# A change to a kernel

A Trainium2 kernel in raw Bass. Each change is traced through the code before it is run; then its result is given, and at the end why.

## The inputs

From the reference program:

~~~python
D_MODEL = 1024
BATCH = 1
SEQ = 256
DEPTH = 1
CHUNK = 64
EPS = 1e-6
GLA_HEADS = 4
GLA_DK = 128
GLA_DV = 128
GLA_LOWRANK = 16
GLA_TAU = 16.0
GLA_QK = GLA_HEADS * GLA_DK
GLA_V = GLA_HEADS * GLA_DV
SGU_GROUPS = 4
SGU_GROUP_DIM = 128
SGU_BLOCK = 128
SGU_W = SGU_GROUPS * SGU_GROUP_DIM
PEER_HEADS = 8
PEER_DKEY = 256
PEER_NKEYS = 128
PEER_TOPK = 16
PEER_EXPERTS = PEER_NKEYS * PEER_NKEYS
PEER_TOKEN_BLOCK = 128
IN_COLS = (GLA_QK, GLA_QK, GLA_V, GLA_V, GLA_LOWRANK, SGU_W, SGU_W, D_MODEL, D_MODEL)
IN_WIDTH = sum(IN_COLS)
GRID_W = 64
CTX_LEN = 256
RET_HEADS = 4
RET_DK = 256
RET_DV = 512
RET_CHUNK = 128
FOURIER_GROUPS = 4
FOURIER_DG = 256
D_FF = 2816
ROPE_BASE = 10000.0
N_MOD = 9
RET_QK = RET_HEADS * RET_DK
RET_V = RET_HEADS * RET_DV
FOURIER_W = FOURIER_GROUPS * FOURIER_DG
IN_COLS_2 = 2 * RET_QK + 2 * RET_V + FOURIER_W + 2 * D_MODEL
_drawn_inputs = setup_inputs
def setup_inputs(seed=0):
    out = dict(first_inputs(seed))
    for name, value in second_inputs(seed + 1).items():
        if name != "x":
            out[name + "_2"] = value
    return out
def setup_inputs(seed=0):
    import zlib
    import numpy as np
    out = dict(_drawn_inputs(seed))
    spreads = {}
    factors = {'gla_norm_g': 3.865,
     'sgu_ln_g': 6.014,
     'sgu_ln_b': 6.093,
     'sgu_b': 3.85,
     'final_g': 2.771,
     'c_ctx_2': 3.789,
     'b_ada_2': 3.154,
     'norm_ffn1_2': 8.0,
     'norm_mix_2': 8.0,
     'ret_gn_w_2': 25.823,
     'norm_ffn2_2': 31.095,
     'norm_final_2': 8.103}
    for name, (base, spread) in spreads.items():
        noise = np.random.default_rng([zlib.crc32(name.encode()), seed]).standard_normal(out[name].shape)
        drawn = base * np.exp(spread * noise) if base else spread * noise
        out[name] = __import__('jax').numpy.asarray(drawn.astype(out[name].dtype))
    for name, factor in factors.items():
        out[name] = (out[name] * factor).astype(out[name].dtype)
    return out
~~~

## The kernel

This version passes the check below. Parts that the changes do not touch are left out, as marked.

~~~python
import concourse.bass as bass
from concourse import mybir
from contextlib import ExitStack
F32 = mybir.dt.float32
F32R = mybir.dt.float32r
U32 = mybir.dt.uint32
ACT = mybir.ActivationFunctionType
ALU = mybir.AluOpType
AXX = mybir.AxisListType.X
P = 128
D = 1024
KB = D // P
T = 256
TT = T // P
EPS = 1e-6
HEADS = 4
CHUNK = 64
NCK = T // CHUNK
TAU = 16.0
PEER_HEADS, TOPK, NKEYS = 8, 16, 128
SLOTS = PEER_HEADS * TOPK
NEG = -3.0e38
FF = 2816 // P
# ... lines 24 to 33 stand in the diff
    ("feat", 28),
# ... lines 35 to 42 stand in the diff
    ("four", 8),
# ... lines 44 to 47 left out
C0, _n = {}, 0
for _name, _count in ORDER:
    C0[_name] = _n
    _n += _count
NCH = _n
# ... lines 53 to 58 left out
NCOLS = _n
# ... lines 60 to 66 stand in the diff
    def __init__(self, eng, sem, spacer=None):
        self.eng, self.sem, self.spacer, self.n, self.it, self.per = eng, sem, spacer, 0, None, 0
    def link(self, ins):
        self.n += 1
        ins.then_inc(self.sem, 1)
        self.eng.wait_ge(self.sem, at(self.n, self.per, self.it))
    def apart(self):
        self.eng.sem_inc(self.spacer, 1)
    def begin(self, it, per):
        self.it, self.per, self.start = it, per, self.n
# ... lines 77 to 79 left out
        self.it, self.per = None, 0
# ... lines 81 to 86 left out
def build(nc, a, out):
    ctx = ExitStack()
    with ctx:
        s = Sems(nc, ctx)
        base = 16512
        place = [0]
        def sb(name, shape, offset=None, dt=F32):
            size = 4
            for d in shape[1:]:
                size *= d
            if offset is None:
                offset = place[0]
            place[0] = offset + (size + 31) // 32 * 32
            return nc.alloc_sbuf_tensor_at(name, shape, dt, offset=base + offset)
        RAW = sb("RAW", [P, 4, 1024], 0)
        WH = sb("WH", [P, 4, 1024], dt=F32R)
        WL = sb("WL", [P, 4, 1024], dt=F32R)
        H = sb("H", [P, KB, T])
        XH = sb("XH", [P, KB, T], dt=F32R)
        XL = sb("XL", [P, KB, T], dt=F32R)
        AHP = place[0]
        AH = sb("AH", [P, 2, T], dt=F32R)
        AL = sb("AL", [P, 2, T], dt=F32R)
        REG = place[0]
        G = sb("G", [P, NKEYS, T])
        CL = sb("CL", [P, NCOLS])
        MOD = sb("MOD", [P, MODB, 2])
# ... lines 114 to 120 stand in the diff
        CS = sb("CS", [P, KB, 32])
        SELM = sb("SELM", [P, 2])
# ... lines 123 to 127 left out
        ALR = sb("ALR", [32, T])
# ... lines 129 to 143 left out
        LNG = sb("LNG", [P, 512])
        LNB = sb("LNB", [P, 512])
        ST6 = sb("ST6", [P, TT, 6])
        MV = sb("MV", [P, TT, 2])
        TMPM = sb("TMPM", [P, 2, T])
# ... lines 149 to 156 stand in the diff
        ML = sb("ML", [P, KB, T], dt=F32R)
        SC = sb("SC", [P, 16, TT, NKEYS], REG)
# ... lines 159 to 167 left out
        VAL = sb("VAL", [P, TT, PEER_HEADS, TOPK])
# ... lines 169 to 172 left out
        EQ = sb("EQ", [P, PEER_HEADS, TOPK, TOPK])
# ... lines 174 to 186 stand in the diff
        HX = sb("HX", [P, KB, 2 * T], 57344)
        XH2 = sb("XH2", [P, KB * 2 * T], REG, dt=F32R)
# ... lines 189 to 193 left out
        HT = sb("HT", [P, 2, 2 * T])
# ... lines 195 to 201 stand in the diff
        R3 = place[0]
# ... lines 203 to 229 left out
        ps = ctx.enter_context(nc.psum_tensor("ps", [P, 8, 512], F32))
# ... lines 231 to 237 left out
        landed = [s[f"raw_landed{j}"] for j in range(4)]
        hi_ready = s["hi_ready"]
        lo_ready = s["lo_ready"]
        chunk_done = s["chunk_done"]
        ring_evac = s["ring_evac"]
        ADA, ADA_END = C0["ada"], C0["ada"] + MODB
        def split_index(c):
            return c if c < ADA else c - MODB
        U_ALR, U_FEAT = 3, 4
# ... lines 247 to 253 stand in the diff
        block = ctx.enter_context(nc.Block())
        @block.sync
        def _(sp):
            def load(slot, c, count=0):
                sp.dma_start(RAW[:, slot, :], a["wstream"][c]).then_inc(landed[slot], 16)
            sp.dma_start(H[:, :, :], a["xT"]).then_inc(s["x_landed"], 16)
            sp.dma_start(CL[:, :], a["cols"]).then_inc(s["cols_landed"], 16)
            for c in range(4):
# ... lines 262 to 285 stand in the diff
                sp.dma_start(out[:, k, :], HX[:, k, 0:T]).then_inc(s["out_written"], 16)
# ... lines 287 to 306 stand in the diff
            pool.dma_start(IDENT2[:, :], a["ident"]).then_inc(s["tables_landed"], 16)
            pool.wait_ge(s["norm_out"], (N_FINAL + 1) * KB)
            pool.dma_start(DIST[:, :, :, :], a["dist"]).then_inc(s["tables_landed"], 16)
            pool.wait_ge(chunk_done, C0["heads"])
# ... lines 311 to 316 left out
        def _(act):
            step = Tally(act, s["act_step"])
            def split_hi(c, it=None, n=0):
                slot = c % 4
                act.wait_ge(landed[slot], at(16 * (c // 4 + 1), 4 * n, it))
                if c >= 4:
                    act.wait_ge(chunk_done, at(c - 3, n, it))
                act.activation(WH[:, slot, :], RAW[:, slot, :], ACT.Copy).then_inc(hi_ready, 1)
# ... lines 325 to 337 left out
            def norm(n, src, tmp, rms, xh, ready, shift=None):
# ... lines 339 to 342 left out
                if xh is not None:
# ... lines 344 to 350 stand in the diff
            split_hi(1)
# ... lines 352 to 354 left out
            for c in range(0, 13):
                split_hi(c + 2)
                if c in (4, 8, 12):
                    n = c // 4 - 1
                    act.wait_ge(chunk_done, c + 1)
                    act.activation((KT, VT, SV)[n][:, :, :], ps[:, 4 + 2 * (n % 2):6 + 2 * (n % 2), :],
                                   (ACT.Copy, ACT.Copy, ACT.Gelu_apprx_tanh)[n]).then_inc(s["tok_ready"], 1)
# ... lines 362 to 413 left out
            def scores(i, j, it):
                act.wait_ge(s["scores_ready"], at(j + 5, 4, it) if it is not None else i + 5)
                dst = SC[:, bass.ds(it * 4 + j, 1), :, :] if it is not None else SC[:, i:i + 1, :, :]
                act.activation(dst, ps[:, 4 + j, 0:2 * P].rearrange("p (o a k) -> p o a k", o=1, a=TT),
                               ACT.Copy).then_inc(s["sc_ready"], 1)
            act.sem_inc(s["sc_ready"], 4)
            with act.Fori(0, 3) as it:
# ... lines 421 to 424 left out
                        scores(None, j - 1, it)
# ... lines 426 to 438 stand in the diff
            act.activation(CS[:, :, 0:2], CS2[:, :, :], ACT.Silu).then_inc(s["cs_ready"], 1)
# ... lines 440 to 489 stand in the diff
            with act.Fori(0, (CTX_E - 2) // 4) as it:
# ... lines 491 to 497 stand in the diff
                    act.wait_ge(s["ctx_early"], 16)
# ... lines 499 to 501 left out
                    norm_root(N_CTX1, RMS5[:, C_])
# ... lines 503 to 517 stand in the diff
                    if ahead:
                        split_hi(c + 2, it, 4)
                        split_hi(c + 3, it, 4)
                    act.wait_ge(chunk_done, at(c + 1, 4, it))
# ... lines 522 to 525 left out
                    act.activation(dst, HT[:, f, 0:width].unsqueeze(1), ACT.Copy).then_inc(s["ffn_hi"], 1)
# ... lines 527 to 626 left out
        def _(dve):
            step = Tally(dve, s["dve_step"], s["dve_spacer"])
            def split_lo(c, it=None, n=0):
                slot = c % 4
                dve.wait_ge(hi_ready, at(split_index(c) + 1, n, it))
                dve.tensor_tensor(WL[:, slot, :], RAW[:, slot, :], WH[:, slot, :].bitcast(F32),
                                  ALU.subtract).then_inc(lo_ready, 1)
# ... lines 634 to 658 left out
            norm(N_GLA, H, TMP8, RMS[:, :], XH, XL, lambda k: col("norm1", k))
# ... lines 660 to 666 stand in the diff
                if (round_, j) == (0, 1):
# ... lines 668 to 674 left out
                elif (round_, j) == (0, 3):
                    dve.wait_ge(s["ln_ready"], 1)
                    dve.scalar_tensor_tensor(LOGA[:, :, :], ps[:, 4:6, :], 0.0, LG1[:, :, :], ALU.min,
                                             ALU.subtract).then_inc(s["loga_ready"], 1)
# ... lines 679 to 762 left out
            def top(part, first, heads, sc):
# ... lines 764 to 802 left out
                else:
# ... lines 804 to 816 left out
                    for u in range(heads):
                        h = bass.ds(first + u, 1)
                        dve.tensor_copy(VAL[:, :, h, :], CV[:, u, :, :].unsqueeze(2))
                        ins = dve.tensor_copy(CIU[:, :, h, :], CI[:, u, :, :].unsqueeze(2))
# ... lines 821 to 833 stand in the diff
                step.begin(it, 11)
# ... lines 835 to 857 left out
            dve.wait_ge(s["val_exp"], 1)
# ... lines 859 to 863 left out
            ins.then_inc(s["sel_ready"], 1)
            dve.wait_ge(s["lgd_ready"], 1)
            dve.scalar_tensor_tensor(LGD[:, 3, :], LGD[:, 0, :], 0.0, LGD[:, 2, :], ALU.min,
# ... lines 867 to 886 stand in the diff
                                         CL[:, COLS[name]:COLS[name] + KB].unsqueeze(2).to_broadcast([P, KB, 2]),
# ... lines 888 to 913 stand in the diff
            with dve.Fori(0, (CTX_E - 2) // 4) as it:
# ... lines 915 to 921 stand in the diff
# ... lines 922 to 925 left out
# ... lines 926 to 944 stand in the diff
# ... lines 945 to 947 left out
                    dve.wait_ge(chunk_done, at(c + 2, 4, it))
                    dve.wait_ge(s["ffn_silu"], at(n * FF + i0 + f + 1, 2, it))
                    dve.tensor_tensor(HT[:, f, 0:width], TA[:, f, 0:width], ps[:, 2 * f + 1, 0:width],
                                      ALU.mult).then_inc(s["ffn_prod"], 1)
                    dve.wait_ge(s["ffn_hi"], at(n * FF + i0 + f + 1, 2, it))
                    b = slice(i0 + f, i0 + f + 1) if it is None else bass.ds(it * 2 + (i0 + f), 1)
                    dve.tensor_tensor(HIDL[:, b, 0:width], HT[:, f, 0:width].unsqueeze(1),
                                      HIDH[:, b, 0:width].bitcast(F32), ALU.subtract).then_inc(s["ffn_lo"], 1)
# ... lines 956 to 1085 left out
        def _(pe):
            def split_ready(c, it=None, n=0):
                pe.wait_ge(lo_ready, at(split_index(c) + 1, n, it))
            def bank_free(u, it=None, n=4):
                if u >= 4:
                    pe.wait_ge(ring_evac, at(u - 3, n, it))
            def product(dst, wh, wl, xh, xl, start, stop, check=True):
                pe.matmul(dst, wh, xh, start=start, stop=False, skip_group_check=not check)
                pe.matmul(dst, wh, xl, start=False, stop=False, skip_group_check=not check)
                return pe.matmul(dst, wl, xh, start=False, stop=stop, skip_group_check=not check)
            def feature_chunk(c, dst, xh, xl, it=None, n=0, k0=0, start=True, stop=True, norm=None, parts=None,
                              done=True):
                split_ready(c, it, n)
                slot = c % 4
                for k in range(KB):
                    if norm is not None:
                        pe.wait_ge(s["norm_lo"], SPLIT_NORM[norm] * KB + k + 1)
                    if parts is not None:
                        pe.wait_ge(parts, k + 1)
                    w = slice(k * P, k * P + P)
                    ins = product(dst, WH[:, slot, w], WL[:, slot, w], xh[:, k0 + k, :], xl[:, k0 + k, :],
                                  start and k == 0, stop and k == KB - 1)
                if done:
                    ins.then_inc(chunk_done, 1)
            def token_chunk(c, part, bank, tiles, xh, xl, it=None, n=0):
# ... lines 1111 to 1121 left out
                ins.then_inc(chunk_done, 1)
            def norm_sum(n, tmp):
                for k in range(KB):
# ... lines 1125 to 1131 stand in the diff
                n, part = divmod(c - 1, 4)
# ... lines 1133 to 1135 left out
            pe.wait_ge(ring_evac, U_FEAT)
            def glu(round_):
                if round_ == 0:
                    pe.wait_ge(s["const_landed"], 16 * 12)
# ... lines 1140 to 1162 left out
                elif round_ == 4:
                    pe.wait_ge(s["state_ready"], 1)
                    for h in range(HEADS):
                        for c in range(NCK):
                            t0 = (h % 2) * T + c * CHUNK
# ... lines 1168 to 1174 left out
                    ins.then_inc(s["og_sum"], 1)
# ... lines 1176 to 1182 stand in the diff
                            dst = ps[:, 4 + g // 2, t0:t0 + P]
# ... lines 1184 to 1203 left out
            with pe.Fori(0, 2) as it:
                for j in range(4):
                    bank_free(U_WOUT + j, it)
                    feature_chunk(C0["wout"] + j, ps[:, (U_WOUT + j) % 4, 0:T], XH, XL, it, 4,
                                  parts=None if j else s["m_lo"])
            norm_sum(N_PEER, TMP8)
            def scores(j, it):
                pe.wait_ge(ring_evac, at(U_WQ + j + 1, 4, it))
# ... lines 1212 to 1216 left out
            pe.sem_inc(s["scores_ready"], 4)
            with pe.Fori(0, 4) as it:
                for j in range(4):
                    bank_free(U_WQ + j, it)
                    feature_chunk(C0["wq"] + j, ps[:, (U_WQ + j) % 4, 0:T], XH, XL, it, 4, norm=None if j else N_PEER)
# ... lines 1222 to 1306 stand in the diff
                    w = slice(k * P, k * P + P)
                    product(ps[:, j, C_], WH[:, (C0["up1"] + j) % 4, w], WL[:, (C0["up1"] + j) % 4, w],
                            XH2_16[:, k, C_], XL2_16[:, k, C_], k == 0, k == KB - 1)
# ... lines 1310 to 1315 stand in the diff
            context_up(2)
            context_up(3)
            def ffn(n, upc, downc, width, xh, xl):
# ... lines 1319 to 1328 left out
                def hidden(c, k, it=None, step_=4, first=False, last=False):
                    split_ready(c, it, step_)
                    kk = slice(k, k + 1) if it is None else bass.ds(it * 4 + k, 1)
# ... lines 1332 to 1446 left out
def lay_out(x):
# ... lines 1448 to 1451 left out
    def tokens(w):
        return w.reshape(4, 2, P, 512).transpose(0, 2, 1, 3).reshape(4, P, 1024)
# ... lines 1454 to 1457 left out
    parts = [features(np.concatenate([alr, np.zeros((D, P - 16), alr.dtype)], axis=1))]
    parts += [tokens(k), tokens(v), tokens(sv)]
# ... lines 1460 to 1471 stand in the diff
    def ffn(w13, w2):
# ... lines 1473 to 1496 left out
    row, column = (np.arange(T) // 64).astype(np.float32), (np.arange(T) % 64).astype(np.float32)
# ... lines 1498 to 1501 left out
    sidx = np.arange(P)
    same = sidx[:, None] // CHUNK == sidx[None, :] // CHUNK
    f = np.float32
    out = {
# ... lines 1506 to 1512 left out
        "lng": np.repeat(x["sgu_ln_g"], P, axis=0), "lnb": np.repeat(x["sgu_ln_b"], P, axis=0),
# ... lines 1514 to 1522 stand in the diff
        "rope": np.stack([np.cos(ang), np.sin(ang)], axis=1).astype(f),
# ... lines 1524 to 1542 left out
~~~

## The check

Each version is built for the chip and then run in the instruction-level simulator with its race detector on. The run must end, and the outputs must be finite and agree with the reference within bounds. A version can fail by a data race, a semaphore race, a deadlock, NaN or inf, wrong values, a read of memory that it has not written, or a refusal by the build. The simulator fills memory that was never written with NaN and refuses most reads of bytes that still belong to an earlier tile.

## Change 1, to the kernel above

~~~diff
--- before.py
+++ after.py
@@ -24,10 +24,11 @@
 RH, RV = 4, 512
 N_MOD = 9
 MODB = N_MOD * KB
-ADA1 = 10
-ADA2 = MODB // 4 - ADA1
-ADA_EXP = 6
-UNITS = T // 8 // ADA2
+PRE = 32
+PRE_ROW = NKEYS - PRE
+NE = NKEYS - PRE
+UNITS = T // 8
+ADA_UNITS = UNITS - 2
 ORDER = [
     ("alr", 1),
     ("tok", 12),
@@ -35,8 +36,9 @@
     ("branch", 8),
     ("wout", 8),
     ("wq", 16),
+    ("pre", PRE),
     ("ada", MODB),
-    ("peer", 256),
+    ("peer", 256 - PRE),
     ("up1", 2 * FF), ("down1", FF),
     ("heads", 12 * RH),
     ("gates", 16),
@@ -60,7 +62,9 @@
 N_GLA, N_PEER, N_CTX1, N_FINAL, N_FFN1, N_MIX, N_CTXMIX, N_FFN2, N_LAST = range(9)
 SPLIT_NORM = {n: i for i, n in enumerate((N_GLA, N_PEER, N_CTX1, N_FFN1, N_MIX, N_CTXMIX, N_FFN2))}
 NORM_BANK = (4, 4, 3, 4, 4, 0, 4, 4, 0)
-CTX_E = 118
+CTX_E = NE - 10
+def ada_through(n):
+    return min(MODB, (n + 1) * MODB // ADA_UNITS)
 def at(first, step, it):
     return first if it is None else it * step + first
 class Tally:
@@ -114,7 +118,7 @@
         SCG = sb("SCG", [P, 3, KB, 2])
         GH = sb("GH", [P, 2, KB, 2])
         ONES = sb("ONES", [P, P])
-        ZR = sb("ZR", [P, P])
+        IDP = sb("IDP", [P, P])
         EPSC = sb("EPSC", [P, 1])
         LGD = sb("LGD", [P, 4, 8])
         CS2 = sb("CS2", [P, KB, 2])
@@ -149,8 +153,7 @@
         MG = sb("MG", [P, KB, T])
         KEEP = REG + 131072 - 8192
         assert place[0] <= KEEP
-        IDENT = sb("IDENT", [P, P], KEEP)
-        K12T = sb("K12T", [P, 2, P])
+        K12T = sb("K12T", [P, 2, P], KEEP)
         QT = sb("QT", [P, 4, T])
         assert place[0] <= REG + 131072
         MH = sb("MH", [P, KB, T], REG + 28672, dt=F32R)
@@ -174,13 +177,10 @@
         SEL = sb("SEL", [P, 3, TT, PEER_HEADS, TOPK])
         GSUM = sb("GSUM", [P, TT, PEER_HEADS])
         IOTA16 = sb("IOTA16", [P, TOPK])
-        assert place[0] <= REG + 58368
-        MROW = sb("MROW", [P, ADA1 * 512], REG + 58368)
-        assert place[0] <= KEEP
-        OJ = sb("OJ", [P, 2, 8, P], 16384)
-        OI = sb("OI", [P, 2, 8, P])
-        MROW2 = sb("MROW2", [P, ADA2 * 512])
-        assert place[0] <= 49152
+        assert place[0] <= REG + PRE_ROW * 1024
+        OJ = [sb("OJ0", [P, 8, P], 16384 + 3 * 4096), sb("OJ1", [P, 8, P], 16384)]
+        OI = [sb("OI0", [P, 8, P], 32768 + 3 * 4096), sb("OI1", [P, 8, P], 32768)]
+        MROW = sb("MROW", [P, 2, 512], 32768 + 2 * 4096)
         SLT = sb("SLT", [P, 3, T], AHP)
         IOTA = sb("IOTA", [P, P])
         assert place[0] <= REG
@@ -195,7 +195,8 @@
         TMP16 = sb("TMP16", [P, KB, 2 * T], R2)
         RMS5 = sb("RMS5", [P, 2 * T])
         CTX = sb("CTX", [P, KB, T])
-        assert place[0] <= REG + 65536
+        POUT = sb("POUT", [P, TT, D], REG + 102400)
+        assert place[0] <= REG + 131072
         YRH = sb("YRH", [P, 16, T], R2, dt=F32R)
         YRL = sb("YRL", [P, 16, T], dt=F32R)
         GS = sb("GS", [P, 16, T])
@@ -247,7 +248,8 @@
         U_BRANCH = U_FEAT + 28
         U_WOUT = U_BRANCH + 8
         U_WQ = U_WOUT + 8
-        U_GATES = U_WQ + 16
+        U_PRE = U_WQ + 16
+        U_GATES = U_PRE + PRE
         U_PROJ = U_GATES + 16
         U_WOUT2 = U_PROJ + 8
         U_END = U_WOUT2 + 8
@@ -262,24 +264,24 @@
                 load(c, c)
             for dst, name in ((WA2[:, :], "wa2b"), (UM[:, :], "umat"),
                               (BONES[:, :], "bones"), (WST[:, :, :], "wsT"), (BS[:, :], "bs"),
-                              (LNG[:, :], "lng"), (LNB[:, :], "lnb"), (IDENT[:, :], "ident"),
+                              (LNG[:, :], "lng"), (LNB[:, :], "lnb"), (SELM[:, :], "selm"),
                               (K12T[:, :, :], "k12T"), (CS2[:, :, :], "cT"), (LGD[:, 0, :], "decays"),
-                              (SELM[:, :], "selm")):
+                              (IDP[:, :], "ident")):
                 sp.dma_start(dst, a[name]).then_inc(s["const_landed"], 16)
-            with sp.Fori(0, 18) as it:
+            with sp.Fori(0, ADA // 4) as it:
                 for j in range(4):
                     sp.wait_ge(lo_ready, at(j + 1, 4, it))
                     load(j, it * 4 + (j + 4))
-            sp.wait_ge(lo_ready, 73)
-            load(0, 76)
+            sp.wait_ge(lo_ready, ADA)
+            load(0, ADA + 3)
             with sp.Fori(0, MODB // 4) as it:
                 for j in range(4):
-                    sp.wait_ge(chunk_done, at(74 + j, 4, it))
-                    load((77 + j) % 4, it * 4 + (77 + j))
-            with sp.Fori(0, (NCH - 149) // 4) as it:
-                for j in range(4):
-                    sp.wait_ge(lo_ready, at(149 + j - 3 - MODB, 4, it))
-                    load((149 + j) % 4, it * 4 + (149 + j))
+                    sp.wait_ge(chunk_done, at(ADA + 1 + j, 4, it))
+                    load((ADA + 4 + j) % 4, it * 4 + (ADA + 4 + j))
+            with sp.Fori(0, (NCH - ADA_END - 4) // 4) as it:
+                for j in range(4):
+                    sp.wait_ge(lo_ready, at(ADA_END + 4 + j - 3 - MODB, 4, it))
+                    load((ADA_END + 4 + j) % 4, it * 4 + (ADA_END + 4 + j))
             for half in range(2):
                 k = slice(half * KB // 2, half * KB // 2 + KB // 2)
                 sp.wait_ge(s["norm_out"], 8 * KB + k.stop)
@@ -287,20 +289,23 @@
             sp.wait_ge(s["out_written"], 32)
         @block.gpsimd
         def _(pool):
-            for n, (dst, value) in enumerate(((ONES, 1.0), (ZR, 0.0), (EPSC, EPS), (ALR, 1.0))):
+            for n, (dst, value) in enumerate(((ONES, 1.0), (EPSC, EPS), (ALR, 1.0))):
                 pool.memset(dst[:, :], value).then_inc(s["pool_consts"], 1)
                 pool.wait_ge(s["pool_consts"], n + 1)
             pool.wait_ge(s["const_landed"], 16 * 12)
             pool.memset(WST[64:128, :, 0:64], 0.0).then_inc(s["pool_consts"], 1)
-            pool.wait_ge(s["pool_consts"], 5)
-            pool.memset(CS[:, :, :], 0.0).then_inc(s["cs_zeroed"], 1)
             pool.wait_ge(ring_evac, U_WOUT)
             pool.iota(IOTA16[:, :], [[1, TOPK]], 0, 0, allow_small_or_imprecise_dtypes=True).then_inc(s["iota_ready"], 1)
             pool.wait_ge(s["iota_ready"], 1)
-            pool.wait_ge(chunk_done, ADA)
             pool.iota(IOTA[:, :], [[1, P]], 0, 0, allow_small_or_imprecise_dtypes=True).then_inc(s["iota_ready"], 1)
-            pool.wait_ge(s["iota_ready"], 2)
-            pool.wait_ge(chunk_done, C0["peer"] + 3 + 2 * 63 + 1)
+            pool.wait_ge(s["pool_consts"], 4)
+            pool.memset(CS[:, :, :], 0.0).then_inc(s["cs_zeroed"], 1)
+            pool.wait_ge(lo_ready, C0["wq"] + 2)
+            for c in range(C0["wq"] + 2, ADA):
+                pool.wait_ge(hi_ready, c + 1)
+                pool.tensor_tensor(WL[:, c % 4, :], RAW[:, c % 4, :], WH[:, c % 4, :].bitcast(F32),
+                                   ALU.subtract).then_inc(lo_ready, 1)
+            pool.wait_ge(chunk_done, C0["peer"] + PRE + 3 + 2 * 63 + 1)
             pool.dma_start(CTX[:, :, :], a["ctxT"]).then_inc(s["ctx_early"], 16)
             pool.wait_ge(chunk_done, C0["up1"])
             pool.dma_start(HX[:, :, T:2 * T], a["ctxT"]).then_inc(s["ctx_landed"], 16)
@@ -344,7 +349,7 @@
                     for k in range(KB):
                         norm_round(n, k, tmp, xh, shift)
             act.wait_ge(s["x_landed"], 16)
-            act.wait_ge(s["pool_consts"], 4)
+            act.wait_ge(s["pool_consts"], 3)
             for k in range(KB):
                 norm_square(N_GLA, k, H, TMP8)
             split_hi(0)
@@ -426,13 +431,13 @@
                 scores(None, 3, it)
             for j in range(4):
                 c = C0["wq"] + 12 + j
-                if c + 2 < ADA:
-                    split_hi(c + 2)
+                split_hi(c + 2)
                 act.wait_ge(chunk_done, c + 1)
                 act.wait_ge(s["scores_ready"], 13 + j)
                 act.activation(QT[:, j, :], ps[:, (U_WQ + j) % 4, 0:T], ACT.Copy).then_inc(ring_evac, 1)
                 if j:
                     scores(11 + j, j - 1, None)
+            split_hi(C0["pre"] + 2)
             scores(15, 3, None)
             act.wait_ge(s["const_landed"], 16 * 12)
             act.wait_ge(s["cs_zeroed"], 1)
@@ -440,50 +445,71 @@
             step.link(act.activation(LGD[:, 1, :], LGD[:, 0, :], ACT.Abs))
             step.link(act.activation(LGD[:, 1, :], LGD[:, 1, :], ACT.Exp, scale=-1.0))
             act.activation(LGD[:, 2, :], LGD[:, 1, :], ACT.Ln, bias=ONES[:, 0:1]).then_inc(s["lgd_ready"], 1)
-            act.sem_inc(s["mrow_ready"], 2)
-            def mod_rows(g, it=None):
-                act.wait_ge(chunk_done, at(ADA + 4 * g + 4, 8, it))
-                dst = MROW[:, g * 512:g * 512 + 512] if it is None else MROW[:, bass.ds(it * 1024 + 512 * g, 512)]
-                act.activation(dst, ps[:, 6 + g % 2, :], ACT.Copy).then_inc(s["mrow_ready"], 1)
-            with act.Fori(0, ADA_EXP // 2) as it:
-                for q in range(2):
-                    mod_rows(q, it)
-            act.wait_ge(s["vals_ready"], 1)
-            act.activation(VAL[:, :, :, :], VAL[:, :, :, :], ACT.Exp).then_inc(s["val_exp"], 1)
-            for g in range(ADA_EXP, ADA1):
-                mod_rows(g)
-            act.wait_ge(s["slots_turned"], 1)
-            act.activation(SLT[:, 0:2, :], ps[:, 4, :].rearrange("p (a t) -> p a t", t=T), ACT.Copy)
-            act.activation(SLT[:, 2, :], ps[:, 5, 0:T], ACT.Copy).then_inc(s["slots_ready"], 1)
+            for i in range(PRE):
+                c = C0["pre"] + i
+                if i and c + 2 < ADA:
+                    split_hi(c + 2)
+                act.wait_ge(chunk_done, c + 1)
+                act.activation(G[:, PRE_ROW + i, :], ps[:, (U_PRE + i) % 4, 0:T],
+                               ACT.Gelu_apprx_tanh).then_inc(ring_evac, 1)
+                if i == 20:
+                    act.wait_ge(s["vals_ready"], 1)
+                    act.activation(VAL[:, :, :, :], VAL[:, :, :, :], ACT.Exp).then_inc(s["val_exp"], 1)
+                if i == PRE - 5:
+                    act.wait_ge(s["slots_turned"], 1)
+                    act.activation(SLT[:, 0:2, :], ps[:, 4, :].rearrange("p (a t) -> p a t", t=T), ACT.Copy)
+                    act.activation(SLT[:, 2, :], ps[:, 5, 0:T], ACT.Copy).then_inc(s["slots_ready"], 1)
             act.sem_inc(s["g_ready"], 2)
-            for n in range(T // 8):
+            done = 0
+            for n in range(UNITS):
                 act.wait_ge(s["onehot_used"], n + 3)
-                act.activation(G[:, :, 8 * n:8 * n + 8],
-                               ps[:, 2 * (n % 2):2 * (n % 2) + 2, :].rearrange("p b (t i) -> p i (b t)", t=4),
+                act.activation(G[:, 0:PRE_ROW, 8 * n:8 * n + 8],
+                               ps[:, 2 * (n % 2):2 * (n % 2) + 2, :].rearrange("p b (t i) -> p i (b t)", t=4)[:, 0:PRE_ROW, :],
                                ACT.Copy).then_inc(s["g_ready"], 1)
-                if n % UNITS == UNITS - 1:
-                    it = n // UNITS
-                    act.wait_ge(chunk_done, ADA + 4 * ADA1 + 4 * it + 4)
-                    act.activation(MROW2[:, it * 512:it * 512 + 512], ps[:, 6, :], ACT.Copy).then_inc(s["mrow_ready"], 1)
+                while done < MODB // 4 and ada_through(n) >= 4 * done + 4:
+                    act.wait_ge(chunk_done, ADA + 4 * done + 4)
+                    if done >= 2:
+                        act.wait_ge(s["row_turned"], done - 1)
+                    act.activation(MROW[:, done % 2, :], ps[:, 6 + done % 2, :], ACT.Copy).then_inc(s["mrow_ready"], 1)
+                    done += 1
             PC = C0["peer"]
+            PQ = PC + PRE
+            def pre_hi(i, it=None):
+                if it is not None or i >= 2:
+                    act.wait_ge(chunk_done, at(PC + 2 + i - 2 + 1, 4, it))
+                src = G[:, PRE_ROW + i, :] if it is None else G[:, bass.ds(it * 4 + (PRE_ROW + i), 1), :]
+                dst = AH[:, i % 2, :] if it is None else AH[:, i % 2, :].unsqueeze(1)
+                act.activation(dst, src, ACT.Copy).then_inc(s["a_hi"], 1)
             def expert_hi(e, it=None):
                 act.wait_ge(s["gated_ready"], at(e + 1, 4, it))
-                if it is not None or e >= 2:
-                    act.wait_ge(chunk_done, at(PC + 3 + 2 * (e - 2) + 1, 8, it))
+                act.wait_ge(chunk_done, at(PQ + 3 + 2 * (e - 2) + 1, 8, it) if e >= 2 else PQ + e + 1)
                 src = G[:, e, :] if it is None else G[:, bass.ds(it * 4 + e, 1), :]
                 dst = AH[:, e % 2, :] if it is None else AH[:, e % 2, :].unsqueeze(1)
                 act.activation(dst, src, ACT.Copy).then_inc(s["a_hi"], 1)
             for c in range(4):
                 split_hi(PC + c)
+            act.wait_ge(s["gm_ready"], UNITS + 2)
+            pre_hi(0)
             act.wait_ge(chunk_done, PC + 1)
             act.activation(ps[:, 0, 0:T], ps[:, 0, 0:T], ACT.Gelu_apprx_tanh).then_inc(s["gelu_ready"], 1)
-            expert_hi(0)
+            split_hi(PC + 4)
+            pre_hi(1)
+            with act.Fori(0, PRE // 4 - 1) as it:
+                for i in range(1, 5):
+                    split_hi(PC + 4 + i, it, 4)
+                    pre_hi(i + 1, it)
+            for i in range(PRE - 3, PRE):
+                split_hi(PC + 4 + i)
+                if i < PRE - 1:
+                    pre_hi(i + 1)
+                else:
+                    expert_hi(0)
             def pair(e, it=None):
-                split_hi(PC + 4 + 2 * e, it, 8)
-                act.wait_ge(chunk_done, at(PC + (2 * e if e else 1) + 1, 8, it))
+                split_hi(PQ + 4 + 2 * e, it, 8)
+                act.wait_ge(chunk_done, at(PQ + 2 * e + 1, 8, it) if e else PC + 2)
                 act.activation(ps[:, (e + 1) % 4, 0:T], ps[:, (e + 1) % 4, 0:T],
                                ACT.Gelu_apprx_tanh).then_inc(s["gelu_ready"], 1)
-                split_hi(PC + 5 + 2 * e, it, 8)
+                split_hi(PQ + 5 + 2 * e, it, 8)
                 expert_hi(e + 1, it)
             for e in range(2):
                 pair(e)
@@ -491,7 +517,7 @@
                 for e in range(2, 6):
                     pair(e, it)
             tmp_c, xh_c = TMP16[:, :, C_], XH2_16[:, :, C_]
-            for e in range(CTX_E, 126):
+            for e in range(CTX_E, NE - 2):
                 pair(e)
                 i = e - CTX_E
                 if i < 2:
@@ -503,15 +529,17 @@
                 elif i in (5, 6):
                     for k in range(4 * (i - 5), 4 * (i - 5) + 4):
                         norm_round(N_CTX1, k, tmp_c, xh_c, lambda k: MOD[:, k, 1:2])
-            split_hi(PC + 256)
-            act.wait_ge(chunk_done, PC + 2 * 126 + 1)
-            act.activation(ps[:, 127 % 4, 0:T], ps[:, 127 % 4, 0:T],
+            split_hi(C0["up1"])
+            act.wait_ge(chunk_done, PQ + 2 * (NE - 2) + 1)
+            act.activation(ps[:, (NE - 1) % 4, 0:T], ps[:, (NE - 1) % 4, 0:T],
                            ACT.Gelu_apprx_tanh).then_inc(s["gelu_ready"], 1)
-            expert_hi(127)
-            split_hi(PC + 257)
+            expert_hi(NE - 1)
+            split_hi(C0["up1"] + 1)
+            act.wait_ge(chunk_done, C0["up1"])
+            act.activation(POUT[:, 0, :].rearrange("p (h d) -> p h d", h=2), ps[:, 4:6, :], ACT.Copy).then_inc(s["pout_act"], 1)
             norm(N_FINAL, H, TMP16[:, :, X_], RMS5[:, X_], None, (s["peer_added"], lambda k: k // 2 + 1))
-            split_hi(PC + 258)
-            split_hi(PC + 259)
+            split_hi(C0["up1"] + 2)
+            split_hi(C0["up1"] + 3)
             def ffn(n, up, down, width):
                 def up_block(f, i0, it=None, ahead=True):
                     c = up + 2 * (i0 + f)
@@ -660,7 +688,7 @@
             for c in range(0, 13):
                 split_lo(c + 2)
                 if c == 0:
-                    dve.wait_ge(s["pool_consts"], 5)
+                    dve.wait_ge(s["pool_consts"], 4)
                     dve.wait_ge(chunk_done, 1)
                     dve.tensor_copy(ALR[0:16, :], ps[0:16, 3, 0:T]).then_inc(ring_evac, U_FEAT)
             def glu(round_, j):
@@ -821,13 +849,9 @@
                     step.link(ins)
             with dve.Fori(0, 3) as it:
                 step.begin(it, 11)
-                for j in range(4):
-                    split_lo(C0["wq"] + j + 2, it, 4)
-                    if j:
-                        top(j - 1, it, 1, it * 2 + 2)
+                for part in range(3):
+                    top(part, it, 1, it * 2 + 2)
                 step.end(3)
-            split_lo(ADA - 2)
-            split_lo(ADA - 1)
             for part in range(3):
                 top(part, 3, 1, 8)
             with dve.Fori(0, (PEER_HEADS - 4) // 2) as it:
@@ -867,20 +891,58 @@
                                      ALU.subtract).then_inc(s["lgd_done"], 1)
             dve.wait_ge(s["slots_ready"], 1)
             dve.wait_ge(s["iota_ready"], 2)
-            for n in range(T // 8):
-                q = n % 2
-                dve.wait_ge(s["onehot_used"], n + 1)
+            wide = [P, 8, P]
+            def onehots(n):
+                q, tok = n % 2, slice(8 * n, 8 * n + 8)
+                if n < 2:
+                    dve.wait_ge(chunk_done, ADA - 1 + n)
+                else:
+                    dve.wait_ge(s["onehot_used"], n + 1)
+                dve.tensor_tensor(OJ[q][:, :, :], IOTA[:, :].unsqueeze(1).to_broadcast(wide),
+                                  SLT[:, 1, tok].unsqueeze(2).to_broadcast(wide), ALU.is_equal)
                 for t in range(8):
-                    tok = slice(8 * n + t, 8 * n + t + 1)
-                    dve.tensor_scalar(OJ[:, q, t, :], IOTA[:, :], SLT[:, 1, tok], None, ALU.is_equal)
-                    ins = dve.tensor_scalar(OI[:, q, t, :], IOTA[:, :], SLT[:, 0, tok], SLT[:, 2, tok],
+                    own = slice(8 * n + t, 8 * n + t + 1)
+                    ins = dve.tensor_scalar(OI[q][:, t, :], IOTA[:, :], SLT[:, 0, own], SLT[:, 2, own],
                                             ALU.is_equal, ALU.mult)
                 ins.then_inc(s["onehot_ready"], 1)
+            def gated_rows(n):
+                dve.wait_ge(s["g_ready"], n + 3)
+                g = G[:, PRE_ROW:NKEYS, 8 * n:8 * n + 8]
+                rows = ps[:, 2 * (n % 2):2 * (n % 2) + 2, :].rearrange("p b (t i) -> p i (b t)", t=4)
+                dve.tensor_tensor(g, rows[:, PRE_ROW:NKEYS, :], g, ALU.mult).then_inc(s["gm_ready"], 1)
+            dve.sem_inc(s["gm_ready"], 2)
+            onehots(0)
+            dve.wait_ge(ring_evac, U_GATES)
+            for n in range(UNITS):
+                if n + 1 < UNITS:
+                    onehots(n + 1)
+                gated_rows(n)
+            PC = C0["peer"]
+            dve.wait_ge(lo_ready, ADA)
+            split_lo(PC)
             dve.wait_ge(s["mod_turned"], 1)
             bada = CL[:, COLS["bada"]:COLS["bada"] + MODB].unsqueeze(2).to_broadcast([P, MODB, 2])
-            step.link(dve.tensor_tensor(MOD[:, :, :], ps[:, 7, 0:2 * MODB].rearrange("p (m c) -> p m c", c=2),
+            step.link(dve.tensor_tensor(MOD[:, :, :], ps[:, 5, T:T + 2 * MODB].rearrange("p (m c) -> p m c", c=2),
                                         bada, ALU.add))
             dve.sem_inc(s["mod_ready"], 1)
+            for c in range(1, 4):
+                split_lo(PC + c)
+            PQ = PC + PRE
+            def expert(e, it=None):
+                q = e % 4
+                dve.wait_ge(s["gelu_ready"], at(e + 1, 4, it))
+                g = G[:, e:e + 1, :] if it is None else G[:, bass.ds(it * 4 + e, 1), :]
+                dve.tensor_tensor(g, ps[:, q, 0:T].unsqueeze(1), g, ALU.mult).then_inc(s["gated_ready"], 1)
+            def row_lo(p, row, it=None):
+                g = G[:, row:row + 1, :] if it is None else G[:, bass.ds(it * 4 + row, 1), :]
+                dve.wait_ge(s["a_hi"], at(p + 1, 4, it))
+                dve.tensor_tensor(AL[:, p % 2:p % 2 + 1, :], g, AH[:, p % 2:p % 2 + 1, :].bitcast(F32),
+                                  ALU.subtract).then_inc(s["a_lo"], 1)
+            def pre_lo(i, it=None):
+                row_lo(i, PRE_ROW + i, it)
+            def expert_lo(e, it=None):
+                row_lo(PRE + e, e, it)
+            pre_lo(0)
             for n, name in enumerate(("ffn1", "mix", "ffn2")):
                 sc = MOD[:, 24 * n + 8:24 * n + 16, :]
                 dve.scalar_tensor_tensor(SCG[:, n, :, :], sc, 1.0,
@@ -888,26 +950,23 @@
                                          ALU.add, ALU.mult)
             dve.tensor_scalar(GH[:, 0, :, :], MOD[:, 16:24, :], 0.5, None, ALU.mult)
             step.link(dve.tensor_scalar(GH[:, 1, :, :], MOD[:, 64:72, :], 0.5, None, ALU.mult))
-            PC = C0["peer"]
-            def expert(e, it=None):
-                q = e % 4
-                dve.wait_ge(s["gelu_ready"], at(e + 1, 4, it))
-                g = G[:, e:e + 1, :] if it is None else G[:, bass.ds(it * 4 + e, 1), :]
-                dve.tensor_tensor(g, ps[:, q, 0:T].unsqueeze(1), g, ALU.mult).then_inc(s["gated_ready"], 1)
-            def expert_lo(e, it=None):
-                g = G[:, e:e + 1, :] if it is None else G[:, bass.ds(it * 4 + e, 1), :]
-                dve.wait_ge(s["a_hi"], at(e + 1, 4, it))
-                dve.tensor_tensor(AL[:, e % 2:e % 2 + 1, :], g, AH[:, e % 2:e % 2 + 1, :].bitcast(F32),
-                                  ALU.subtract).then_inc(s["a_lo"], 1)
-            for c in range(4):
-                split_lo(PC + c)
-            dve.wait_ge(s["g_ready"], T // 8 + 2)
+            split_lo(PC + 4)
+            pre_lo(1)
+            with dve.Fori(0, PRE // 4 - 1) as it:
+                for i in range(1, 5):
+                    split_lo(PC + 4 + i, it, 4)
+                    pre_lo(i + 1, it)
+            for i in range(PRE - 3, PRE):
+                split_lo(PC + 4 + i)
+                if i < PRE - 1:
+                    pre_lo(i + 1)
+            dve.wait_ge(s["g_ready"], UNITS + 2)
             expert(0)
             expert_lo(0)
             def pair(e, it=None):
-                split_lo(PC + 4 + 2 * e, it, 8)
+                split_lo(PQ + 4 + 2 * e, it, 8)
                 expert(e + 1, it)
-                split_lo(PC + 5 + 2 * e, it, 8)
+                split_lo(PQ + 5 + 2 * e, it, 8)
                 expert_lo(e + 1, it)
             for e in range(2):
                 pair(e)
@@ -915,7 +974,7 @@
                 for e in range(2, 6):
                     pair(e, it)
             tmp_c = TMP16[:, :, C_]
-            for e in range(CTX_E, 126):
+            for e in range(CTX_E, NE - 2):
                 pair(e)
                 i = e - CTX_E
                 if i == 3:
@@ -926,19 +985,21 @@
                 elif i in (6, 7):
                     for k in range(4 * (i - 6), 4 * (i - 6) + 4):
                         norm_rest(N_CTX1, k, tmp_c, XH2_16[:, :, C_], XL2_16[:, :, C_], lambda k: MOD[:, k, 1:2])
-            split_lo(PC + 256)
-            expert(127)
-            expert_lo(127)
-            split_lo(PC + 257)
+            split_lo(C0["up1"])
+            expert(NE - 1)
+            expert_lo(NE - 1)
+            split_lo(C0["up1"] + 1)
             dve.sem_inc(s["ffn_prod"], 2)
             dve.wait_ge(chunk_done, C0["up1"])
+            dve.tensor_copy(POUT[:, 1, :].rearrange("p (h d) -> p h d", h=2), ps[:, 6:8, :]).then_inc(s["pout_dve"], 1)
+            dve.wait_ge(s["pout_turned"], 1)
             for b in range(4):
                 hb = H[:, 2 * b:2 * b + 2, :]
                 dve.tensor_tensor(hb, hb, ps[:, 4 + b, :].rearrange("p (g t) -> p g t", t=T),
                                   ALU.add).then_inc(s["peer_added"], 1)
             norm(N_FINAL, H, HX[:, :, X_], RMS5[:, X_], None, None, lambda k: col("final", k))
-            split_lo(PC + 258)
-            split_lo(PC + 259)
+            split_lo(C0["up1"] + 2)
+            split_lo(C0["up1"] + 3)
             def ffn(n, up, down, width):
                 def up_block(f, i0, it=None, ahead=True):
                     c = up + 2 * (i0 + f)
@@ -1125,7 +1186,7 @@
                     pe.wait_ge(s["norm_sq"], n * KB + k + 1)
                     ins = pe.matmul(ps[:, NORM_BANK[n], 0:T], ONES[:, :], tmp[:, k, :], start=(k == 0), stop=(k == KB - 1))
                 ins.then_inc(s["norm_sum"], 1)
-            pe.wait_ge(s["pool_consts"], 4)
+            pe.wait_ge(s["pool_consts"], 3)
             norm_sum(N_GLA, TMP8)
             feature_chunk(0, ps[:, 3, 0:T], XH, XL, norm=N_GLA)
             for c in range(1, 13):
@@ -1176,7 +1237,7 @@
                 elif round_ == 6:
                     pe.wait_ge(s["vn_ready"], 1)
                     pe.wait_ge(s["og_ready"], 1)
-                    pe.wait_ge(s["pool_consts"], 5)
+                    pe.wait_ge(s["pool_consts"], 4)
                     for g in range(4):
                         for nb in range(TT):
                             t0 = (g % 2) * T + nb * P
@@ -1222,85 +1283,104 @@
                     if j:
                         scores(j - 1, it)
                 scores(3, it)
-            pe.wait_ge(s["cs_ready"], 1)
+            def pre_up(i, it=None):
+                bank_free(U_PRE + i, it)
+                feature_chunk(C0["pre"] + i, ps[:, (U_PRE + i) % 4, 0:T], XH, XL, it, 4)
+            with pe.Fori(0, PRE // 4 - 1) as it:
+                for i in range(4):
+                    pre_up(i, it)
             pe.wait_ge(s["sc_ready"], 16 + 4)
-            def mod_chunk(c, j, bank, it=None, n=0):
-                pe.wait_ge(landed[c % 4], at(16 * (c // 4 + 1), 4 * n, it))
+            pe.wait_ge(s["sel_ready"], 1)
+            for n in range(3):
+                for tt in range(TT):
+                    ins = pe.transpose(ps[:, 4 + n // 2, (n % 2) * T + tt * P:(n % 2) * T + tt * P + P],
+                                       SEL[:, n, tt, :, :].rearrange("p h k -> p (h k)"), IDP[:, :])
+            ins.then_inc(s["slots_turned"], 1)
+            for i in range(PRE - 4, PRE):
+                pre_up(i)
+            def mod_chunk(i):
+                c, bank = ADA + i, 6 + (i // 4) % 2
+                pe.wait_ge(landed[c % 4], 16 * (c // 4 + 1))
                 for kk in range(2):
-                    k = 2 * j + kk
+                    k = 2 * (i % 4) + kk
                     rows = slice(32 * (k % 4), 32 * (k % 4) + 32)
                     ins = pe.matmul(ps[rows, bank, :], CS[:, k, :], RAW[:, c % 4, kk * 512:kk * 512 + 512],
                                     start=(k < 4), stop=(k >= 4))
                 ins.then_inc(chunk_done, 1)
-            def turn_rows(rows, m0, count):
-                for i in range(count):
-                    m = m0 + i
-                    ins = pe.matmul(ps[:, 7, 2 * m:2 * m + 2], rows[:, i * P:i * P + P], SELM[:, :], start=True, stop=True)
+            def turn_row(g):
+                pe.wait_ge(s["mrow_ready"], g + 1)
+                for i in range(4):
+                    m = T + 2 * (4 * g + i)
+                    ins = pe.matmul(ps[:, 5, m:m + 2], MROW[:, g % 2, i * P:i * P + P], SELM[:, :], start=True, stop=True)
+                ins.then_inc(s["row_turned"], 1)
                 return ins
-            with pe.Fori(0, ADA1 // 2) as it:
-                for q in range(2):
-                    pe.wait_ge(s["mrow_ready"], at(q + 1, 2, it))
-                    for j in range(4):
-                        mod_chunk(ADA + 4 * q + j, j, 6 + q, it, 8)
-            pe.wait_ge(s["mrow_ready"], ADA1 + 2)
-            turn_rows(MROW, 0, 4 * ADA1)
-            pe.wait_ge(s["sel_ready"], 1)
-            for n in range(3):
-                for tt in range(TT):
-                    ins = pe.transpose(ps[:, 4 + n // 2, (n % 2) * T + tt * P:(n % 2) * T + tt * P + P],
-                                       SEL[:, n, tt, :, :].rearrange("p h k -> p (h k)"), IDENT[:, :])
-            ins.then_inc(s["slots_turned"], 1)
+            pe.wait_ge(s["cs_ready"], 1)
+            pe.wait_ge(s["const_landed"], 16 * 12)
+            pe.wait_ge(ring_evac, U_GATES)
             pe.sem_inc(s["onehot_used"], 2)
-            for n in range(T // 8):
-                q, it = n % 2, n // UNITS
+            done = 0
+            for n in range(UNITS):
+                q = n % 2
                 pe.wait_ge(s["onehot_ready"], n + 1)
                 pe.wait_ge(s["g_ready"], n + 1)
+                pe.wait_ge(s["gm_ready"], n + 1)
                 for t in range(8):
-                    ins = pe.matmul(ps[:, 2 * q + t // 4, (t % 4) * P:(t % 4) * P + P], OJ[:, q, t, :],
-                                    OI[:, q, t, :], start=True, stop=True)
+                    ins = pe.matmul(ps[:, 2 * q + t // 4, (t % 4) * P:(t % 4) * P + P], OJ[q][:, t, :], OI[q][:, t, :],
+                                    start=True, stop=True)
                 ins.then_inc(s["onehot_used"], 1)
-                if n % UNITS == 0:
-                    pe.wait_ge(s["mrow_ready"], ADA1 + 2 + it)
-                mod_chunk(ADA + 4 * ADA1 + n, n % UNITS, 6)
-            pe.wait_ge(s["mrow_ready"], MODB // 4 + 2)
-            turn_rows(MROW2, 4 * ADA1, 4 * ADA2).then_inc(s["mod_turned"], 1)
+                while done < ada_through(n):
+                    if done >= 8 and done % 4 == 0:
+                        pe.wait_ge(s["mrow_ready"], done // 4 - 1)
+                    mod_chunk(done)
+                    done += 1
+                    if done >= 6 and done % 4 == 2:
+                        turn_row(done // 4 - 1)
+            turn_row(MODB // 4 - 1)
+            pe.sem_inc(s["mod_turned"], 1)
             PC = C0["peer"]
             def up(e, c, it=None):
                 feature_chunk(c, ps[:, e % 4, 0:T], XH, XL, it, 8)
-            def down(e, c, it=None, last=False):
-                split_ready(c, it, 8)
-                pe.wait_ge(s["a_lo"], at(e + 1, 4, it))
-                for m in range(KB):
-                    w = slice(m * P, m * P + P)
-                    ins = product(ps[:, 4 + m // 2, (m % 2) * T:(m % 2) * T + T], WH[:, c % 4, w], WL[:, c % 4, w],
-                                  AH[:, e % 2, :], AL[:, e % 2, :], False, last, check=False)
+            def down(e, p, c, it=None, n=8, first=False, last=False):
+                split_ready(c, it, n)
+                pe.wait_ge(s["a_lo"], at(p + 1, 4, it))
+                for tt in range(TT):
+                    for half in range(2):
+                        t, d = slice(tt * P, tt * P + P), slice(half * 512, half * 512 + 512)
+                        dst = ps[:, 4 + 2 * tt + half, :]
+                        pe.matmul(dst, AH[:, e % 2, t], WH[:, c % 4, d], start=first, stop=False)
+                        pe.matmul(dst, AL[:, e % 2, t], WH[:, c % 4, d], start=False, stop=False)
+                        ins = pe.matmul(dst, AH[:, e % 2, t], WL[:, c % 4, d], start=False, stop=last)
                 ins.then_inc(chunk_done, 1)
-            pe.wait_ge(s["g_ready"], T // 8 + 2)
+            PQ = PC + PRE
+            pe.wait_ge(s["g_ready"], UNITS + 2)
+            pe.wait_ge(s["gm_ready"], UNITS + 2)
             up(0, PC)
             up(1, PC + 1)
             pe.wait_ge(s["mod_ready"], 1)
-            for b in range(4):
-                for i in range(4):
-                    pe.matmul(ps[:, 4 + b, i * P:i * P + P], ZR[0:1, :], ONES[0:1, :], start=(i == 0), stop=False,
-                              skip_group_check=True)
+            down(0, 0, PC + 2, first=True)
+            with pe.Fori(0, PRE // 4 - 1) as it:
+                for i in range(1, 5):
+                    down(i, i, PC + 2 + i, it, 4)
+            for i in range(PRE - 3, PRE):
+                down(i, i, PC + 2 + i)
             def pair(e, it=None):
                 if e >= 2:
                     pe.wait_ge(s["gated_ready"], at(e - 1, 4, it))
-                up(e + 2, PC + 2 + 2 * e, it)
-                down(e, PC + 3 + 2 * e, it)
+                up(e + 2, PQ + 2 + 2 * e, it)
+                down(e, PRE + e, PQ + 3 + 2 * e, it)
             for e in range(2):
                 pair(e)
             with pe.Fori(0, (CTX_E - 2) // 4) as it:
                 for e in range(2, 6):
                     pair(e, it)
-            for e in range(CTX_E, 126):
+            for e in range(CTX_E, NE - 2):
                 if e == CTX_E + 3:
                     pe.wait_ge(s["norm_rms"], N_CTX1 + 1)
                 pair(e)
                 if e == CTX_E + 1:
                     norm_sum(N_CTX1, TMP16[:, :, C_])
-            down(126, PC + 254)
-            down(127, PC + 255, last=True)
+            down(NE - 2, NKEYS - 2, C0["up1"] - 2)
+            down(NE - 1, NKEYS - 1, C0["up1"] - 1, last=True)
             def context_up(j):
                 split_ready(C0["up1"] + j)
                 for k in range(KB):
@@ -1310,6 +1390,13 @@
             pe.wait_ge(s["ffn_prod"], 2)
             pe.wait_ge(s["norm_lo"], (SPLIT_NORM[N_CTX1] + 1) * KB)
             context_up(0)
+            pe.wait_ge(s["pout_act"], 1)
+            pe.wait_ge(s["pout_dve"], 1)
+            for m in range(KB):
+                for tt in range(TT):
+                    t0 = (m % 2) * T + tt * P
+                    ins = pe.transpose(ps[:, 4 + m // 2, t0:t0 + P], POUT[:, tt, m * P:m * P + P], IDP[:, :])
+            ins.then_inc(s["pout_turned"], 1)
             norm_sum(N_FINAL, TMP16[:, :, X_])
             context_up(1)
             norm_sum(N_FFN1, TMP16[:, :, X_])
@@ -1460,12 +1547,13 @@
     parts += [features(np.concatenate([q, r, su, ga, gb], axis=1))]
     parts += [features(np.concatenate([x["w_branch_a"][0], x["w_branch_b"][0]], axis=0)), features(x["w_out"][0])]
     parts += [features(x["peer_wq"][0])]
-    parts += [tokens(x["w_ada_2"][0][:, n:n + 512]) for n in range(0, N_MOD * D, 512)]
     up = features(x["peer_u"][0].T)
     down = x["peer_v"][0].reshape(P, P, D)
-    order = [up[0:1], up[1:2]]
-    for e in range(P):
-        if e + 2 < P:
+    parts += [up[PRE_ROW:NKEYS]]
+    parts += [tokens(x["w_ada_2"][0][:, n:n + 512]) for n in range(0, N_MOD * D, 512)]
+    order = [up[0:1], up[1:2], down[PRE_ROW:NKEYS]]
+    for e in range(NE):
+        if e + 2 < NE:
             order.append(up[e + 2:e + 3])
         order.append(down[e:e + 1])
     parts += order
@@ -1514,9 +1602,9 @@
         "k12T": np.stack([x["peer_k1"][0].T, x["peer_k2"][0].T], axis=1),
         "cT": np.stack([vec(x["c_2"][0]), vec(x["c_ctx_2"])], axis=2),
         "decays": np.repeat(np.concatenate([x["decay_fwd_2"], x["decay_bwd_2"]], axis=1), P, axis=0),
-        "selm": ((sidx[:, None] % 32) == np.arange(2)[None, :]).astype(f),
         "umat": ((sidx[:, None] > sidx[None, :]) & same).astype(f) / f(TAU),
         "bones": (sidx[:, None] // CHUNK == np.arange(2)[None, :]).astype(f) / f(TAU),
+        "selm": ((sidx[:, None] % 32) == np.arange(2)[None, :]).astype(f),
         "ident": np.eye(P, dtype=f),
         "dist": np.stack([fwd, bwd], axis=1).astype(f),
         "mask": np.stack([i >= j, j >= i], axis=1).astype(f),
~~~

### Trace

1. Hunks in order.
- Constants: PRE=32, PRE_ROW=NE=96, UNITS=32, ADA_UNITS=30. ORDER gains "pre". C0: wq=57, pre=73, ADA=105, ADA_END=177, PC=177, PQ=209, up1=401. CTX_E=86.
- ZR becomes IDP. IDENT goes and K12T moves to KEEP. OJ, OI and MROW now alias slots of WH (16384..32768) and WL (32768..49152). POUT is new at REG+102400.
- U_PRE and U_GATES shift ring_evac.
- SP: load loops are recounted.
- Pool: takes over split_lo for chunks 59..104; the IOTA iota and the CS memset move.
- ACT: pre gelu into G rows 96..127, partial G copy, MROW ring, pre_hi, POUT[:,0].
- DVE: onehots, gated_rows, MOD from bank 5, pre_lo, POUT[:,1].
- PE: pre_up, turn_row into bank 5, token-major down, POUT transposes.
- Host: wstream order.

2. SP counts. The old ADA was 73, matching `wait_ge(lo_ready, 73)`. Now `Fori(0, 26)` loads chunks 4..107, and chunk c+4 waits lo_ready ≥ c+1. Chunk 108 goes to slot 0 (108%4=0) after lo_ready ≥ 105. The ada loop loads 109..180, chunk 109 after chunk_done ≥ 106, meaning its slot's occupant 105 is consumed. The last loop starts at 181 with wait 181−3−72=106 = split_index(177)+1. NCH was 149+4k and is unchanged, so (NCH−181)/4 is whole. The counts agree.

3. Two incrementers of lo_ready. DVE makes values up to 59 (chunk 58). Pool waits `lo_ready ≥ C0["wq"]+2` = 59, then makes 60..105. DVE waits `lo_ready ≥ ADA` before `split_lo(PC)`. The handovers are ordered both ways. Pool's operands are SBUF only. The WL overwrite is covered through hi_ready, which follows `chunk_done ≥ c−3`.

4. pool_consts: three memsets give 3, WST gives 4, and every reader's wait was lowered by one. Pool's `wait_ge(pool_consts, 4)` is reachable. The second iota follows `iota_ready ≥ 1`.

5. IOTA moves earlier: the wait `chunk_done ≥ ADA` is removed, leaving `ring_evac ≥ U_WOUT`. AHP..REG holds AH and AL, 2048 bytes each. SLT takes 3072 bytes from AHP, so IOTA lies at AHP+3072..3584, inside AL. Printed uses of AL begin at pre_lo, after gm_ready=34 via a_hi. Any earlier use lies in lines left out. On the printed lines nothing else touches these bytes before the one-hot phase ends.

6. G rows 96..127 start at REG+98304. The assert bounds the selection buffers below that. KEEP = REG+122880 is row 120, so K12T covers row 120 and QT rows 121..124, written at i=24..28. ACT's gelu at i=24 waits chunk_done ≥ 98, a PE matmul issued after all scores matmuls, and matmuls complete in order. ACT's own QT writes were read by scores, which PE finished first. Rows 0..95 are overwritten after onehot_used ≥ 3, which follows the SEL transposes and DVE's completed onehot_ready. These accesses are ordered.

7. One-hot aliases. OJ0/OI0 sit in slot 3, last used by chunk 103; `chunk_done ≥ ADA−1` = 104 covers it. OJ1/OI1 sit in slot 0, chunk 104, and wait 105. MROW sits in WL slot 2 (chunk 102), written after chunk_done ≥ 109. Reuse: split_hi(177) writes WH slot 1 after chunk_done ≥ 174. split_hi(179), slot 3, waits 176; split_hi(180), slot 0, waits 177. ada_through(29)=72, so chunk_done=177 arrives at n=29, before units 30 and 31 are consumed. Does split_hi overwrite OJ early? ACT reaches it only after `onehot_used ≥ n+3` = 34 at n=31, so no. split_lo(178) into MROW's slot comes after DVE's `wait_ge(mod_turned, 1)`, examined in step 10.

8. Banks 0..3 in the one-hot phase. ACT copies bank pair n%2 and raises g_ready to n+3. gated_rows(n) waits g_ready ≥ n+3, so ACT and DVE never read the pair together. PE unit n+2 waits g_ready and gm_ready ≥ n+3. Rows 0:96 (ACT) and 96:128 (DVE) of G are disjoint. DVE order is onehots(n+1), waiting onehot_used ≥ n+2 (unit n−1), then gated_rows(n); PE unit n needs only onehots(n) and gated_rows(n−2). No cycle forms.

9. MROW ring. ada_through: 2, 4, 7, 9, 12, 14. PE turns row 0 at done=6 (n=2), waiting mrow_ready ≥ 1. ACT issues that copy at n=1 after chunk_done ≥ 109, which PE made at n=1. At done=8 PE waits mrow_ready ≥ 1 before reusing bank 6. ACT row 2 (n=4) waits row_turned ≥ 1, already made. Row 17 is copied at n=29 after row_turned ≥ 16 (done=66), and PE's final turn_row waits mrow_ready ≥ 18. Bank 5 against the SLT copy: turn_row follows onehot_ready, which follows slots_ready. Columns reach 256+144=400 ≤ 512.

10. mod_turned. The old line attached it to the matmul: `turn_rows(...).then_inc(s["mod_turned"], 1)`. The new lines are `turn_row(MODB // 4 - 1)` followed by `pe.sem_inc(s["mod_turned"], 1)`. The matmul's own increment goes to row_turned (18), and the printed waits on row_turned stop at 16. The Trainium skill, page "PSUM — Partial Sum Buffer", states that a sequencer-only semaphore operation waits only for earlier instructions to be dispatched, so it is no completion signal for a matmul. DVE then runs `wait_ge(mod_turned, 1)` and reads `ps[:, 5, T:T+2*MODB]`, including columns 392..399 written by row 17.
Does another DVE wait cover that write? gated_rows(31) waits g_ready ≥ 34, which follows onehot_used=34, the unit-31 matmuls. PE issues turn_row(17) after those, so that chain covers rows up to 16 only. `split_lo(PC)` waits hi_ready ≥ 106, from ACT's split_hi(177), which knows chunk_done ≥ 177 and onehot_used=34 and nothing later. `lo_ready ≥ 105` is older still. Nothing orders the four writes of row 17 against the DVE read of the same bytes in bank 5. The same gap leaves split_lo(178), writing WL slot 2, unordered against turn_row(17) reading MROW[:,1]. Both are data races on every schedule.

11. Neighbouring sem_incs. `dve.sem_inc(mod_ready)` follows `step.link`, which waits on the instruction's completion. The sem_incs on gm_ready, g_ready and onehot_used are credits that carry no data.

12. Later places. pre_hi(i) waits chunk_done ≥ PC+i+1, the down of row i−2 (chunk PC+i). The loops cover rows 2..29, then 30, 31 and expert_hi(0), which waits PQ+1=210 (chunk 209, row 30). In `pair(e)` called from the loop e ≥ 2, so the conditional holds. down opens each bank with `start=first` over 512 columns, one bank per output. The final downs are chunks 399 and 400, matching the host order 2+32+94+96=224. POUT spans rows 100..107 of G, dead after chunk_done ≥ 401. ACT reads banks 4:6 and DVE 6:8; the transposes wait on both. The layout between XH2 and HT is left out.

13. Weighing. Counts, aliases and the ring close without deadlock. The first fault on the printed lines is in step 10: the completion signal for the last turn_row was replaced by a sequencer increment, leaving PE's write and DVE's read of bank 5 unordered. mod_turned has one increment and one wait, so a semaphore race is unlikely. The forecast is a data race at the MOD read.

Verdict before the run: it fails with a data race (chance of passing: 10 in 100).

### Result

The version failed with a data race.

~~~text
PsumBankConflict: PSUM bank conflict (core 0): DVE READ(ps) and the earlier PE WRITE(ps) both use PSUM bank 5, partitions 0-31, and nothing orders them: the earlier instruction is PE instruction #2964 and engine DVE is only synchronized with PE instructions through #2960.
Prior Instruction I-7186 :  PE Matmult out=[dt.float32@ps_set+2958:[[4096, 128], [1, 2]]] in=[dt.float32@SELM_68_set:[[2, 128], [1, 2]], dt.float32@MROW_121_set+896:[[1024, 128], [1, 128]]] start_tensor_calc=True stop_tensor_calc=True tile_size=(128, 128) tile_position=(0, 0)  update:S[row_turned]++1
Current Instruction I-3563 : DVE TensorTensor wait:S[mod_turned]>=1 out=[dt.float32@MOD_59_set:[[144, 128], [1, 144]]] in=[dt.float32@ps_set+2816:[[4096, 128], [1, 144]], dt.float32@CL_58_set+76:[[148, 128], [1, 72], [0, 2]]] op=AluOpType.add  update:S[dve_step]++1
~~~

## Trying a fix

Step 10 found it: the message's PE matmul, writing bank 5 columns 398 and 399, carries only `row_turned`, while the DVE read waits on `mod_turned`. DVE must wait for all 18 matmul-attached `row_turned` increments; that wait also orders `split_lo(PC + 1)` after the MROW reads.

~~~diff
--- before.py
+++ after.py
@@ -921,5 +921,5 @@
             dve.wait_ge(lo_ready, ADA)
             split_lo(PC)
-            dve.wait_ge(s["mod_turned"], 1)
+            dve.wait_ge(s["row_turned"], MODB // 4)
             bada = CL[:, COLS["bada"]:COLS["bada"] + MODB].unsqueeze(2).to_broadcast([P, MODB, 2])
             step.link(dve.tensor_tensor(MOD[:, :, :], ps[:, 5, T:T + 2 * MODB].rearrange("p (m c) -> p m c", c=2),
@@ -1337,5 +1337,4 @@
                         turn_row(done // 4 - 1)
             turn_row(MODB // 4 - 1)
-            pe.sem_inc(s["mod_turned"], 1)
             PC = C0["peer"]
             def up(e, c, it=None):
~~~

`turn_row` runs once for each of rows 0 to 17, so `row_turned` reaches exactly 18 and the DVE wait covers the last matmul. PE finishes that row without needing MOD, so no cycle forms, and ACT's waits up to 16 keep their meaning. The remaining risk is a later fault hidden so far, in the new down path, the POUT transposes or a left-out layout line; the printed counts there agree. Chance of passing: 80 in 100.

The patched version passed the check.

The pass confirms that the wait on `row_turned` ≥ 18 orders the MOD read; that it also mends the MROW reuse follows from the code, not from a test of its own, and the patched version was not run on a chip. It cures the fault. "DVE must wait for all 18" is too strong: a PE wait for 18 before `pe.sem_inc(s["mod_turned"], 1)` would also order both.

## Why change 1 failed

The deciding rule comes from the Trainium skill, page "PSUM — Partial Sum Buffer": an increment attached to a matmul fires on its completion, and matmuls complete in program order, so the last one covers the rows before it. In the kernel before the change, `.then_inc(s["mod_turned"], 1)` on the last matmul protected the MOD read.

A chip could be harmed too: the same page says that colliding reads return wrong data.

The trace in hindsight. Step 10 decided it, and the run reported the first of its two races.

The second, `split_lo(178)` writing WL slot 2 against `turn_row(17)` reading `MROW[:, 1]`, was not reported, since the run stopped earlier. The patched version does not have it, because `split_lo(PC + 1)` follows the wait on `row_turned` ≥ 18.

Step 5 (earlier use of AL under IOTA) and step 12 (layout near POUT) rested on left-out lines, and step 6 leaned on unprinted lines of `scores`. The patched version keeps those lines, and its pass settles them for the simulator only.

To carry over. When a change moves a `.then_inc` off a matmul and signals with `pe.sem_inc` after it, check what the consumer of that PSUM bank waits on: the read is ordered, for example, by a wait that counts an increment attached to the last producing matmul or to a later one, by an increment on a drain instruction after it, or by a `pe.sem_inc` that PE reaches only after a wait for such an increment.
